# A change to a kernel

A Trainium2 kernel in raw Bass. Each change is traced through the code before it is run; then its result is given, and at the end why.

## The inputs

From the reference program:

~~~python
D_MODEL = 1024
BATCH = 1
SEQ = 256
DEPTH = 1
CHUNK = 64
N_META = 16
N_HEADS = 8
HEAD_DIM = 64
V_HEAD_DIM = 2 * HEAD_DIM
ATT_QK = N_HEADS * 2 * HEAD_DIM
ATT_V = N_HEADS * V_HEAD_DIM
CONV_CH = D_MODEL
CONV_K = 31
D_FF = 2816
FFN_CONV_K = 3
QB = 128
NEG_INF = -1e30
IN_COLS = 2 * ATT_QK + ATT_V + 2 * CONV_CH + 2 * D_MODEL
N_MEM = 256
EPS = 1e-6
NEG = -1e30
A_HEADS = 16
A_HEAD_DIM = 64
A_WIDTH = A_HEADS * A_HEAD_DIM
MOBA_BLOCK = 256
MOBA_TOPK = 3
MOBA_Q_CHUNK = 32
ROPE_THETA = 10000.0
B_HEADS = 8
B_KEY_DIM = 128
B_VAL_DIM = D_MODEL // B_HEADS
B_KEY_WIDTH = B_HEADS * B_KEY_DIM
B_VAL_WIDTH = B_HEADS * B_VAL_DIM
HGRN_CHUNK = 64
X_HEADS = 4
X_HEAD_DIM = D_MODEL // X_HEADS
FFN_HIDDEN = ((8 * D_MODEL + 3 * 256 - 1) // (3 * 256)) * 256
IN_WIDTHS = (A_WIDTH, A_WIDTH, A_WIDTH, B_KEY_WIDTH, B_KEY_WIDTH, B_VAL_WIDTH, B_VAL_WIDTH, D_MODEL, D_MODEL)
IN_WIDTH = A_WIDTH * 3 + B_KEY_WIDTH * 2 + B_VAL_WIDTH * 2 + D_MODEL * 2
def setup_inputs(seed=0):
    out = dict(first_inputs(seed))
    for name, value in second_inputs(seed + 1).items():
        if name != "x":
            out[name + "_2"] = value
    return out
def setup_inputs(seed=0):
    import zlib
    import numpy as np
    out = dict(_drawn_inputs(seed))
    spreads = {}
    factors = {'lambda_k1': 3.355,
     'lambda_q2': 3.542,
     'conv_dw_b': 3.691,
     'conv_ln_b': 6.857,
     'ffn_dw_b': 3.499,
     'norm_mix_g_2': 5.071,
     'hgrn_lb_logits_2': 3.103,
     'hgrn_norm_g_2': 8.0,
     'norm_x_g_2': 8.0,
     'norm_mem_g_2': 8.0,
     'norm_ffn_g_2': 16.42,
     'final_norm_g_2': 7.768}
    for name, (base, spread) in spreads.items():
        noise = np.random.default_rng([zlib.crc32(name.encode()), seed]).standard_normal(out[name].shape)
        drawn = base * np.exp(spread * noise) if base else spread * noise
        out[name] = __import__('jax').numpy.asarray(drawn.astype(out[name].dtype))
    for name, factor in factors.items():
        out[name] = (out[name] * factor).astype(out[name].dtype)
    return out
~~~

## The kernel

This version passes the check below. Parts that the changes do not touch are left out, as marked.

~~~python
from contextlib import ExitStack
import concourse.bass as bass
from concourse import mybir
F32 = mybir.dt.float32
F32R = mybir.dt.float32r
I32 = mybir.dt.int32
ALU = mybir.AluOpType
ACT = mybir.ActivationFunctionType
AX = mybir.AxisListType.X
P = 128
D = 1024
KB = D // P
SEQ = 256
META = 16
T1 = META + SEQ
LEAD = 2
Q0 = META - LEAD
TQ = T1 - Q0
# ... lines 19 to 21 left out
TAPS = 31
# ... lines 23 to 35 left out
TABLE = [
    ("norm_mix_w", KB), ("subln_w", 1), ("conv_dw_w", KB * TAPS), ("conv_dw_b", KB), ("conv_ln_w", KB),
# ... lines 38 to 43 left out
AT = {}
TABLE_W = 0
for _name, _w in TABLE:
    AT[_name] = TABLE_W
    TABLE_W += _w
PHASES = [
    ("heads1", 4, (0, 1, 2, 3, 0, 1, 2, 3), (2,) * 8),
    ("mem_v", 1, (0, 1, 2, 3), (2,) * 4),
# ... lines 52 to 58 left out
    ("heads2", 4, (0, 1, 2, 0, 1, 2, 1, 2), (2,) * 8),
    ("branch_a", 1, (0, 1, 2, 3), (2,) * 4),
    ("branch_b", 1, (0, 1, 2, 3), (2,) * 4),
    ("mix_out2", 1, (0, 1, 2, 3), (2,) * 4),
    ("cross_q", 1, (0, 1, 2, 3), (2,) * 4),
    ("cross_out", 1, (0, 1, 2, 3), (2,) * 4),
    ("up2", 5, (0, 1, 2, 3), (2,) * 4),
    ("up2_end", 1, (0, 1), (2,) * 2),
    ("down2", 2, (2, 3, 0, 1), (1,) * 4),
    ("down2_end", 1, (2, 3, 0), (1, 1, 4)),
]
SPLIT = ("heads1", "mem_v", "up1", "up1_end", "down1", "down1_end", "forget", "heads2", "mix_out2", "cross_q", "up2", "up2_end", "down2", "down2_end")
HIGH, LOW = 4, 6
# ... lines 72 to 78 stand in the diff
        chunk, done, landed, used = 0, 0, [0] * RING, [0] * 4
# ... lines 80 to 86 stand in the diff
            self.split_at[name] = split
            split += iters * len(slots) * (name in SPLIT) + SPARE * (name == "heads2")
            chunk += iters * len(slots)
            done += iters * sum(tiles)
            for s in slots:
                landed[s] += iters
            for b in banks:
                used[b] += iters
        self.chunks = chunk
    def landed(self, phase, i, c):
        _, _, landed, _, _, slots, _, _ = self.at[phase]
# ... lines 98 to 104 left out
    def done(self, phase, i, t):
        _, done, _, _, _, _, tiles, _ = self.at[phase]
        return i * sum(tiles) + (done + t + 1)
    def bank(self, phase, t):
        return self.at[phase][7][t]
    def before(self, phase, i, t):
        _, _, _, used, _, _, _, banks = self.at[phase]
        b = banks[t]
        return i * banks.count(b) + (1 + used[b] + banks[:t].count(b))
STREAM = Stream()
CREDITED = ("tile_read", "bank_full", "bank_read", "probs_ready", "level_ready", "decay_ready", "conv_ready", "act_ready")
INPUTS = {"mix1": 0, "mem": 1, "ffn1": 2, "mix2": 3, "mixed2": 4, "cross": 5, "ffn2": 6}
def credit(name):
    return 1 if name.startswith(CREDITED) else 0
BODY = {}
BODY[('tensor', 'heads1')] = {'kv_ready': 1, 'bank_read4': 4, 'probs_ready': 4, 'bank_read6': 4, 'bank_read7': 4}
BODY[('tensor', 'heads2')] = {'bank_read7': 4, 'khs_ready': 2, 'level_ready': 16, 'bank_read2': 2, 'bank_read3': 4, 'bank_read4': 4, 'probs_ready': 4, 'bank_read5': 4, 'bank_read6': 2}
# ... lines 122 to 128 stand in the diff
BODY[('vector', 'up2')] = {}
BODY[('gpsimd', 'up1')] = {'act_ready0': 2, 'hidden_high': 4, 'act_ready1': 2}
BODY[('gpsimd', 'heads2')] = {'decay_ready': 16}
BODY[('gpsimd', 'up2')] = {'hidden_high': 4}
class Tally:
    def __init__(self, engine):
        self.engine, self.base, self.inside, self.i, self.body = engine, {}, {}, None, {}
    def before(self, sem, k=1):
        v = self.now(sem)
        (self.base if self.i is None else self.inside)[sem.name] = \
            (self.base if self.i is None else self.inside).get(sem.name, 0 if self.i is not None else credit(sem.name)) + k
        return v
# ... lines 141 to 148 stand in the diff
    def enter(self, loop, i):
        self.i, self.loop, self.inside = i, loop, {}
        self.body = BODY.get((self.engine, loop), {})
    def leave(self, iters):
        check_body(self.engine, self.loop, self.inside, self.body)
        for name, k in self.inside.items():
            self.base[name] = self.base.get(name, credit(name)) + iters * k
        self.i = None
def check_body(engine, loop, found, stated):
    assert found == stated, (engine, loop, found)
def hold(eng, sem, value):
    if not (isinstance(value, int) and value <= 0):
        eng.wait_ge(sem, value)
def blocks_kernel(nc, a):
    ctx = ExitStack()
    with ctx:
# ... lines 165 to 170 left out
        def sem(name):
            return ctx.enter_context(nc.semaphore(name))
        ring = sb("ring", [P, RING, KB * CW])
        table = sb("table_sb", [P, TABLE_W])
        res = sb("res", [P, KB, T1])
        res2 = sb("res2", [P, KB, SEQ])
        xT = sb("xT", [P, KB, T1])
        sq = sb("sq", [P, KB, T1])
        k_mem = sb("k_mem", [P, KB, SEQ])
        v_mem = sb("v_mem", [P, 2, D])
        glu = sb("glu", [P, KB, TAPS - 1 + T1])
        conv = sb("conv", [P, KB, TQ])
        branch = sb("branch", [P, 3 * KB, TQ])
        gates, att = branch[:, 0:2 * KB, :], branch[:, 2 * KB:3 * KB, :]
        act = sb("act", [P, FT, SEQ])
        work = sb("work", [P, 4864])
        root = sb("root", [P, T1])
        rinv = sb("rinv", [P, T1])
        small = sb("small", [P, 96])
        parts = rounded("parts", [P, RING - HIGH, KB * CW], "ring", HIGH * KB * CW)
        x_high = rounded("x_high", [P, KB, T1], "xT")
        x_low = rounded("x_low", [P, KB, TQ], "glu")
        act_high = rounded("act_high", [P, FT, SEQ], "act")
        act_low = rounded("act_low", [P, FT, TQ], "branch")
        x_low1 = rounded("x_low1", [P, KB, T1], "act", KB * SEQ)
# ... lines 196 to 198 left out
        ps = ctx.enter_context(nc.psum_tensor("ps", [P, 8, 512], F32))
        def carve(region, at, *shape):
            n = 1
            for d in shape:
                n *= d
            flat = region[:, at:at + n]
            if len(shape) == 1:
                return flat
            if len(shape) == 2:
                return flat.rearrange("p (a b) -> p a b", b=shape[1])
            return flat.rearrange("p (a b c) -> p a b c", b=shape[1], c=shape[2])
        def col(name, j=0, n=1):
            return table[:, AT[name] + j:AT[name] + j + n] if isinstance(j, int) else \
                table[:, bass.ds(j + AT[name], n)]
        ones, ident = col("ones", 0, P), col("ident", 0, P)
        qT = carve(work, 0, 2, TQ)
        kT = carve(work, 516, 2, T1)
# ... lines 216 to 226 stand in the diff
        aM = carve(work, 256, HEADS, META)
        aMT = carve(work, 384, HEADS, LEAD)
        taps = carve(work, 0, 8, SEQ)
        silu_g = carve(work, 2048, 4, SEQ)
        actf = act[:, :, :].rearrange("p a b -> p (a b)")
        mem = carve(actf, 0, KB, SEQ)
        att_root = carve(actf, 2048, 2, 4 * TQ)
        vM = carve(actf, 4608, D)
        bT = conv_f = conv[:, :, :].rearrange("p a b -> p (a b)")
        bT = carve(conv_f, 0, HEADS, SEQ)
        gluf = glu[:, :, :].rearrange("p a b -> p (a b)")
        kh = carve(gluf, 0, HEADS, SEQ)
        attf = branch[:, :, :].rearrange("p a b -> p (a b)")[:, 2 * KB * TQ:3 * KB * TQ]
# ... lines 240 to 244 left out
        q_r = carve(work, 0, 2, SEQ)
        k_r = carve(work, 512, 2, SEQ)
        rope_t = carve(work, 1024, 2, SEQ)
        vA = carve(work, 1536, 2, CW)
        iN = carve(work, 2048, 2, CW)
        p2 = carve(work, 2560, 3 * P)
        p2T = carve(work, 2944, 3 * P)
        tanh_q = carve(work, 3328, 2, SEQ)
        qh = carve(work, 3840, 2, SEQ)
# ... lines 254 to 262 left out
        cos = carve(work, 4352, SEQ)
        sin = carve(work, 4608, SEQ)
        tanh_o = carve(actf, 4992, 2, SEQ)
        branch_t = carve(work, 0, 2, SEQ)
        head_root = carve(work, 512, 2, 4 * SEQ)
        rope_a, rope_b, rope_c = (carve(work, 3072 + SEQ * j, SEQ) for j in range(3))
# ... lines 269 to 271 left out
        pX = carve(work, 0, 2, SEQ)
        pXT = carve(work, 512, 2, SEQ)
        nmax, rsum, rden, coef = (small[:, 2 * j:2 * j + 2] for j in range(4))
        neg_lam, lam_t, sub_w = small[:, 8:9], small[:, 10:14], small[:, 14:15]
        m_max, m_sum = small[0:LEAD, 16:32], small[0:LEAD, 32:48]
        lb, one_lb, lb_t = small[:, 48:56], small[:, 56:64], small[:, 64:88]
        hgrn_g = small[:, 88:96]
        table_in, res_in, mem_in, pos_in, out_sent = (sem(n) for n in ("table_in", "res_in", "mem_in", "pos_in", "out_sent"))
        landed = [sem(f"chunk_landed{s}") for s in range(RING)]
        tile_done = sem("tile_done")
        tile_read = [sem(f"tile_read{b}") for b in range(4)]
        bank_full = {b: sem(f"bank_full{b}") for b in range(2, 8)}
        bank_read = {b: sem(f"bank_read{b}") for b in range(2, 8)}
        dve_step, act_step, pool_step = sem("dve_step"), sem("act_step"), sem("pool_step")
        consts_ready = sem("consts_ready")
        squared, rooted, normed = sem("squared"), sem("rooted"), sem("normed")
        max_ready, probs_ready = sem("max_ready"), sem("probs_ready")
        kv_ready = sem("kv_ready")
        conv_ready = sem("conv_ready")
        meta_shift, meta_exp, meta_probs, meta_T, meta_done = (sem(n) for n in ("meta_shift", "meta_exp", "meta_probs", "meta_T", "meta_done"))
        att_gated = sem("att_gated")
        centered, conv_root, conv_scaled, conv_act = (sem(n) for n in ("centered", "conv_root", "conv_scaled", "conv_act"))
        mixed = sem("mixed")
        tap0, gate_act = sem("tap0"), sem("gate_act")
        act_ready = [sem("act_ready0"), sem("act_ready1")]
        forget_ready, log_ready, cum_ready, lb_exp = sem("forget_ready"), sem("log_ready"), sem("cum_ready"), sem("lb_exp")
        angle_ready, rope_ready = sem("angle_ready"), sem("rope_ready")
        diff_ready, decay_ready, level_ready, khs_ready = (sem(n) for n in ("diff_ready", "decay_ready", "level_ready", "khs_ready"))
        hgrn_ready, tanh_ready = sem("hgrn_ready"), sem("tanh_ready")
        split_high, split_low = sem("split_high"), [sem("split_low0"), sem("split_low1")]
        x_high_ready, x_low_ready, hidden_high, hidden_low = (sem(n) for n in ("x_high_ready", "x_low_ready", "hidden_high", "hidden_low"))
        place_waited, diff_waited = sem("place_waited"), sem("diff_waited")
        def spread(x, width):
            return x.rearrange("p (j o) -> p j o", o=1).to_broadcast([x.shape[0], x.shape[1], width])
# ... lines 306 to 317 left out
        def _(sp):
            for k in range(0, KB, 2):
                sp.dma_start(res[:, k:k + 2, :], a["h_in"][:, k:k + 2, :]).then_inc(res_in, 16)
            for s in [*tile_read, *bank_full.values(), *bank_read.values(), probs_ready, level_ready, decay_ready, conv_ready, *act_ready]:
                sp.sem_inc(s, 1)
            last = [[] for _ in range(RING)]
            def load(phase, i, c, free):
                first, _, _, _, _, slots, _, _ = STREAM.at[phase]
                for sem_, value in free:
                    sp.wait_ge(sem_, value)
                sp.dma_start(ring[:, slots[c], :], a["weights"][i * len(slots) + (first + c)]).then_inc(landed[slots[c]], 16)
            def used(phase, i, c):
                if phase in SPLIT:
                    return [(split_low[0], STREAM.split(phase, i, c)), (split_low[1], STREAM.split(phase, i, c))]
                return [(tile_done, STREAM.done(phase, i, sum(STREAM.at[phase][6][:c + 1]) - 1))]
            for phase, iters, slots, tiles in PHASES:
# ... lines 334 to 342 left out
                for c in range(len(slots)):
                    last[slots[c]] = used(phase, iters - 1, c)
                    if phase == "branch_a" and c < SPARE:
                        last[slots[c]] += used("heads2", 3, 8 + c)
                    if phase in SPLIT:
                        done = STREAM.done(phase, iters - 1, sum(tiles[:c + 1]) - 1)
                        last[HIGH + STREAM.parity(phase, c)] = last[LOW + STREAM.parity(phase, c)] = [(tile_done, done)]
                if phase == "heads2":
                    last[X_SLOT] = [(tile_done, done)]
                    for slot in range(HIGH, RING):
                        last[slot] = last[slot] + used("heads2", 3, 9)
# ... lines 354 to 357 left out
        def _(pe):
            n = Tally("tensor")
            def tile(phase, i, t, moving, width, ready=None):
                b, c, e = STREAM.bank(phase, t), t // 2, t % 2
                slot = STREAM.at[phase][5][c]
                hold(pe, tile_read[b], STREAM.before(phase, i, t))
# ... lines 364 to 431 left out
            def split_chunk(phase, i, c, width, first=None, x_low=x_low):
                high, low = weight_parts(phase, c)
                banks = [STREAM.bank(phase, 2 * c + e) for e in range(2)]
                def products(es, w, x, begin=False, end=False, ready=None):
                    for k in range(KB):
                        if ready:
                            pe.wait_ge(ready, first + k + 1)
# ... lines 439 to 486 left out
                        split_tile("heads1", i, t, x_high, x_low1, TQ, Q0)
# ... lines 488 to 490 left out
                        split_tile("heads1", i, t, x_high, x_low1, T1)
                    else:
                        pe.wait_ge(x_low_ready, 2 * KB)
                        split_tile("heads1", i, t, mem_high, mem_low, SEQ)
# ... lines 495 to 520 left out
            def mem_v(t):
# ... lines 522 to 597 left out
            def rotate(i, src, t):
                hold(pe, bank_read[2], n.before(bank_read[2]))
                for b in range(2):
                    pe.wait_ge(tile_read[b], STREAM.before("heads2", i, t + b) + 1)
# ... lines 602 to 666 left out
            with pe.Fori(0, 4) as i:
                n.enter("heads2", i)
                def proj(t):
                    if t in (2, 3, 8, 9):
                        split_by_token("heads2", i, t, P * (t % 2), x_high, x_low2)
                    else:
                        split_tile("heads2", i, t, x_high, x_low2, SEQ)
# ... lines 674 to 708 left out
            for b in (2, 3):
                hold(pe, bank_read[b], n.now(bank_read[b]))
# ... lines 711 to 719 left out
            split_chunk("mix_out2", 0, 0, SEQ, first=INPUTS["mixed2"] * KB)
# ... lines 721 to 723 left out
            def scores_x(h):
# ... lines 725 to 727 left out
                pe.wait_ge(tile_read[b], STREAM.before("cross_q", 0, t) + 1)
# ... lines 729 to 741 left out
            def values_x(h):
                hold(pe, bank_read[5], n.now(bank_read[5]))
# ... lines 744 to 750 left out
            for h in range(4):
                split_chunk("cross_q", 0, h, SEQ, first=INPUTS["cross"] * KB if h == 0 else None)
# ... lines 753 to 762 left out
            hold(pe, bank_read[6], n.now(bank_read[6]))
# ... lines 764 to 768 left out
        def _(sc):
            n = Tally("scalar")
            def act_fn(out, src, fn, sem_, **kw):
                ins = sc.activation(out, src, fn, **kw)
                ins.then_inc(sem_, 1)
                n.before(sem_)
                return ins
            def copy_tile(phase, i, t, out, src, scale=1.0, fn=ACT.Copy):
                b = STREAM.bank(phase, t)
                sc.wait_ge(tile_done, STREAM.done(phase, i, t))
                sc.activation(out, src, fn, scale=scale).then_inc(tile_read[b], 1)
            def root_of_mean(bank, width, count, eps, out, sem_):
                sc.wait_ge(bank_full[bank], n.next(bank_full[bank]))
                sc.activation(out, ps[:, bank, 0:width], ACT.Sqrt, bias=col(eps), scale=1.0 / count).then_inc(sem_, 1)
# ... lines 783 to 790 left out
            def x_high_parts(dst, src, width, first):
                for k in range(KB):
                    sc.wait_ge(normed, first + k + 1)
                    sc.activation(dst[:, k, 0:width], src[:, k, 0:width], ACT.Copy).then_inc(x_high_ready, 1)
            sc.dma_start(table[:, :], a["table"]).then_inc(table_in, 16)
# ... lines 796 to 800 left out
            root_of_mean(4, T1, D, "eps6", root[:, :], rooted)
            sc.wait_ge(mem_in, 16)
            for k in range(KB):
                act_fn(k_mem[:, k, :], mem[:, k, :], ACT.Square, squared)
            x_high_parts(x_high, sq, T1, NORMS["mix1"] * KB)
            high_parts("heads1", 0, 0, None)
            high_parts("heads1", 0, 1, None)
            root_of_mean(4, SEQ, D, "eps6", root[:, 0:SEQ], rooted)
            x_high_parts(mem_high, k_mem, SEQ, NORMS["mem"] * KB)
            sc.wait_ge(consts_ready, 1)
            sc.activation(lam_t[:, 2:4], lam_t[:, 0:2], ACT.Exp).then_inc(lb_exp, 1)
            def exps1(u):
                width = META + P * (u % 2 + 1)
# ... lines 814 to 820 stand in the diff
                sc.wait_ge(bank_full[6], n.next(bank_full[6]))
                hold(sc, bank_full[7], n.now(bank_full[7]))
                sc.activation(a1M[0:META, :], ps[0:META, 6, 2 * P:3 * P], ACT.Copy)
                sc.activation(a1T[:, 0:P * (u % 2 + 1)], ps[:, 6, 0:P * (u % 2 + 1)], ACT.Copy).then_inc(bank_read[6], 1)
            def output1(i, u):
                h = u // 2
                sc.wait_ge(bank_full[7], n.next(bank_full[7]))
                sc.activation(att[:, i * 2 + h, LEAD + P * (u % 2):LEAD + P * (u % 2) + P], ps[:, 7, 0:P],
                              ACT.Copy).then_inc(bank_read[7], 1)
            with sc.Fori(0, 4) as i:
                n.enter("heads1", i)
                def ahead1(c):
                    high_parts("heads1", i, c + 2, STREAM.done("heads1", i, 2 * c + 1))
                def tanh1(t, out):
                    bk = STREAM.bank("heads1", t)
                    sc.wait_ge(tile_done, STREAM.done("heads1", i, t))
                    sc.activation(out, ps[:, bk, 0:out.shape[-1]], ACT.Tanh, scale=0.5).then_inc(tile_read[bk], 1)
                hold(sc, bank_full[4], n.before(bank_full[4], 4))
                for t in (0, 1):
                    copy_tile("heads1", i, t, qT[:, t, :], ps[:, STREAM.bank("heads1", t), 0:TQ], HD ** -0.5)
                ahead1(0)
                for t in (2, 3):
                    copy_tile("heads1", i, t, kT[:, t - 2, :], ps[:, STREAM.bank("heads1", t), 0:T1])
                ahead1(1)
                hold(sc, bank_full[7], n.now(bank_full[7]))
                copy_tile("heads1", i, 4, vN[:, 0, :], ps[:, STREAM.bank("heads1", 4), 0:CW])
                for t in range(4):
                    sc.wait_ge(tile_read[STREAM.bank("heads1", t)], STREAM.before("heads1", i, t) + 1)
                sc.activation(qM[:, bass.ds(i * 2, 2), :], qT[:, :, 0:LEAD], ACT.Copy)
                sc.activation(kM[:, bass.ds(i * 2, 2), :], kT[:, :, 0:META], ACT.Copy)
                sc.wait_ge(tile_done, STREAM.done("heads1", i, 5))
                bk = STREAM.bank("heads1", 5)
                sc.activation(vM[0:META, bass.ds(i * CW, CW)], ps[0:META, bk, CW:2 * CW], ACT.Copy)
                sc.activation(v_meta[0:META, :], ps[0:META, bk, CW:2 * CW], ACT.Copy).then_inc(kv_ready, 1)
                sc.activation(vN[:, 1, :], ps[:, bk, 0:CW], ACT.Copy).then_inc(tile_read[bk], 1)
                ahead1(2)
                exps1(0)
                hold(sc, tile_read[STREAM.bank("heads1", 9)], STREAM.before("heads1", i, 9))
                tanh1(6, tanh_b[:, 0, :])
                tanh1(7, tanh_b[:, 1, :])
                ahead1(3)
                turned1(0)
                exps1(1)
                ahead1(4)
                output1(i, 0)
                turned1(1)
                exps1(2)
                tanh1(10, gates[:, i * 2, :])
                tanh1(11, gates[:, i * 2 + 1, :])
                ahead1(5)
                output1(i, 1)
# ... lines 872 to 878 left out
                copy_tile("heads1", i, 14, k_mem[:, i * 2, :], ps[:, STREAM.bank("heads1", 14), 0:SEQ])
                output1(i, 3)
                copy_tile("heads1", i, 15, k_mem[:, i * 2 + 1, :], ps[:, STREAM.bank("heads1", 15), 0:SEQ])
# ... lines 882 to 885 left out
            sc.activation(sM[0:LEAD, :, :], sM[0:LEAD, :, :], ACT.Exp).then_inc(meta_exp, 1)
            def mem_v(t):
                copy_tile("mem_v", 0, t, v_mem[:, t % 2, t // 2 * CW:(t // 2 + 1) * CW],
                          ps[:, STREAM.bank("mem_v", t), 0:CW])
                if t in (1, 3):
                    high_parts("mem_v", 0, t // 2 + 2, STREAM.done("mem_v", 0, t))
            mem_v(0)
            mem_v(1)
            mem_v(2)
            sc.wait_ge(bank_full[6], n.next(bank_full[6]))
            sc.activation(aMT[0:META, :, :], ps[0:META, 6, 0:LEAD * HEADS].rearrange("p (h q) -> p h q", q=LEAD),
                          ACT.Copy).then_inc(meta_T, 1)
            mem_v(3)
            sc.wait_ge(bank_full[7], n.next(bank_full[7]))
            sc.activation(att[:, :, 0:LEAD], ps[:, 7, 0:LEAD * HEADS].rearrange("p (h q) -> p h q", q=LEAD),
                          ACT.Copy).then_inc(bank_read[7], 1)
            sc.wait_ge(bank_read[7], 1 + 4 * 4 + 1)
            for h in range(HEADS):
                act_fn(sq[:, h, 0:TQ], att[:, h, :], ACT.Square, squared)
                if h == 3:
                    mem_v(4)
            n.next(bank_full[4])
            for j in range(4):
                root_of_mean(4 + j, TQ, P, "eps6", att_root[:, 0, j * TQ:(j + 1) * TQ], bank_read[4 + j])
            mem_v(5)
            for j in range(4):
                root_of_mean(4 + j, TQ, P, "eps6", att_root[:, 1, j * TQ:(j + 1) * TQ], bank_read[4 + j])
            mem_v(6)
            mem_v(7)
            for k in range(KB):
                sc.wait_ge(centered, k + 1)
                act_fn(sq[:, k, 0:TQ], conv[:, k, :], ACT.Square, squared)
            n.next(bank_full[4])
            root_of_mean(5, TQ, D, "eps5", root[:, 0:TQ], bank_read[5])
            for k in range(KB):
                sc.wait_ge(conv_scaled, k + 1)
                sc.activation(conv[:, k, :], conv[:, k, :], ACT.Silu, scale=col("conv_ln_w", k),
                              bias=col("conv_ln_b", k)).then_inc(conv_act, 1)
# ... lines 924 to 932 left out
            def squares_of_sum(phase, src, then=None):
                for t in range(KB + 1):
# ... lines 935 to 937 left out
                    if t < KB:
                        b = STREAM.bank(phase, t)
                        sc.wait_ge(tile_read[b], STREAM.before(phase, 0, t) + 1)
                        act_fn(sq[:, t, 0:src(t).shape[-1]], src(t), ACT.Square, squared)
            squares_of_sum("mix_out1", lambda t: res[:, t, Q0:T1], "up1")
            root_of_mean(4, TQ, D, "eps6", root[:, 0:TQ], rooted)
            x_high_parts(x_high, sq, TQ, NORMS["ffn1"] * KB)
# ... lines 945 to 950 left out
            def ffn_taps(up, weights):
                def group(phase, i, j, g):
                    hold(sc, act_ready[g % 2], n.before(act_ready[g % 2], 2))
                    for e in range(4):
# ... lines 955 to 958 left out
                        act_fn(taps[:, 4 * (g % 2) + e, :], ps[:, bk, 0:SEQ], ACT.Identity, tap0,
                               scale=table[:, bass.ds(w * 3 + AT["ffn_dw_w"], 1)] if not isinstance(w, int) else col("ffn_dw_w", 3 * w),
                               bias=table[:, bass.ds(w + AT["ffn_dw_b"], 1)] if not isinstance(w, int) else col("ffn_dw_b", w))
                        if e == 1:
                            for x in range(2):
                                tx = 4 * (g % 2) * (phase == up) + x
                                sc.wait_ge(tile_read[STREAM.bank(phase, tx)], STREAM.before(phase, i, tx) + 1)
                                act_fn(silu_g[:, 2 * (g % 2) + x, :], taps[:, 4 * (g % 2) + x, :], ACT.Silu, gate_act)
# ... lines 967 to 976 left out
            def squares_after_down(down, src):
                for t in range(KB):
                    sc.wait_ge(tile_read[t // 2], STREAM.before(down + "_end", 0, t // 2) + 1)
                    act_fn(sq[:, t, 0:SEQ], src(t), ACT.Square, squared)
            def tables2():
# ... lines 982 to 985 left out
                sc.activation(lb_t[:, 0:16], lb_t[:, 0:16], ACT.Exp).then_inc(lb_exp, 1)
            down_high("down1", tables2)
            high_parts("forget", 0, 0, STREAM.done("down1_end", 0, 1))
            squares_after_down("down1", lambda t: res[:, t, META:T1])
# ... lines 990 to 996 left out
            for t in range(KB):
                copy_tile("forget", 0, t, bT[:, t, :], ps[:, STREAM.bank("forget", t), 0:SEQ], fn=ACT.Sigmoid)
                if t % 2 == 1:
                    c = t // 2
                    high_parts("forget" if c < 2 else "heads2", 0, c + 2 if c < 2 else c - 2, STREAM.done("forget", 0, t))
# ... lines 1002 to 1006 left out
            def decay(x):
                sc.wait_ge(diff_ready, n.next(diff_ready))
                reuse(x)
                sc.activation(el[:, x % 2, :], dl[:, x % 2, :], ACT.Exp).then_inc(decay_ready, 1)
            def cross_decay(i, h):
# ... lines 1012 to 1014 left out
                sc.activation(cross_e[:, 1, :], bh[:, P:SEQ], ACT.Exp).then_inc(decay_ready, 1)
# ... lines 1016 to 1027 left out
            def output2(i, s):
                sc.wait_ge(bank_full[6], n.now(bank_full[6]))
# ... lines 1030 to 1035 left out
            with sc.Fori(0, 4) as i:
                n.enter("heads2", i)
                def copy2(t, out, width=SEQ, **kw):
                    copy_tile("heads2", i, t, out, ps[:, STREAM.bank("heads2", t), 0:width], **kw)
                def ahead2(c):
                    high_parts("heads2", i, c + 2, STREAM.done("heads2", i, 2 * c + 1))
                def tanh2(t, out, sem_):
                    sc.wait_ge(tile_done, STREAM.done("heads2", i, t))
                    sc.activation(out, ps[:, STREAM.bank("heads2", t), 0:SEQ], ACT.Tanh, scale=0.5).then_inc(sem_, 1)
# ... lines 1045 to 1107 left out
            for sem_ in split_low:
                sc.wait_ge(sem_, STREAM.split("heads2", 3, 9))
# ... lines 1110 to 1117 left out
            def exps_x(h):
                sc.wait_ge(max_ready, n.next(max_ready))
                for blk in range(2):
                    ins = sc.activation(pX[:, blk, :], ps[:, 4, blk * SEQ:(blk + 1) * SEQ], ACT.Exp,
                                        bias=nmax[:, blk:blk + 1], accum_out=rsum[:, blk:blk + 1])
                ins.then_inc(bank_read[4], 1)
            def turned_x(h):
                sc.wait_ge(bank_full[5], n.next(bank_full[5]))
                hold(sc, bank_full[6], n.now(bank_full[6]))
# ... lines 1127 to 1156 left out
            def gates2(phase, i, g):
                for x in range(2):
                    t = 4 * (g % 2) * (phase == "up2") + x
                    bv = STREAM.bank(phase, t + 2)
                    hold(sc, tile_read[bv], STREAM.before(phase, i, t + 2))
                    b = STREAM.bank(phase, t)
                    sc.wait_ge(tile_done, STREAM.done(phase, i, t))
                    sc.activation(silu_g[:, 2 * (g % 2) + x, :], ps[:, b, 0:SEQ], ACT.Silu).then_inc(tile_read[b], 1)
# ... lines 1165 to 1174 left out
        def _(ve):
            n = Tally("vector")
            def step(ins):
                ins.then_inc(dve_step, 1)
                ve.wait_ge(dve_step, n.next(dve_step))
# ... lines 1180 to 1191 left out
            ve.memset(glu[:, :, 0:TAPS - 1], 0.0)
            norm(T1, lambda k: res[:, k, :], lambda k: sq[:, k, :], "norm_mix_w", 1)
            x_low_parts(x_low1, sq, x_high, T1, "mix1")
# ... lines 1195 to 1197 left out
            step(ve.reduce_sum(lam_t[:, 0:1], lam[:, 0:HD], AX))
            ve.reduce_sum(lam_t[:, 1:2], lam[:, 2 * HD:3 * HD], AX).then_inc(consts_ready, 1)
            cw = col("conv_dw_w", 0, KB * TAPS)
            step(ve.tensor_scalar(cw, cw, 0.5, None, ALU.mult))
            step(ve.tensor_scalar(sub_w, col("subln_w"), 1.0 - LAMBDA_INIT, None, ALU.mult))
            norm(SEQ, lambda k: mem[:, k, :], lambda k: k_mem[:, k, :], "norm_mem_g_2", 2)
            x_low_parts(mem_low, k_mem, mem_high, SEQ, "mem")
            ve.wait_ge(lb_exp, 1)
            step(ve.tensor_tensor(neg_lam, lam_t[:, 3:4], lam_t[:, 2:3], ALU.subtract))
            step(ve.tensor_scalar(neg_lam, neg_lam, -LAMBDA_INIT, None, ALU.add))
            def maxima1(u):
                width = META + P * (u % 2 + 1)
                ve.wait_ge(bank_full[4], n.next(bank_full[4]))
                step(ve.memset(ps[0:CHUNK, 4:6, width - CHUNK:width], NEG))
                ve.tensor_reduce(nmax, ps[:, 4:6, 0:width], AX, ALU.max, negate=True).then_inc(max_ready, 1)
            def combine1(u):
# ... lines 1214 to 1223 stand in the diff
                ve.wait_ge(tile_read[g], STREAM.before("heads1", i, 6 + h) + 1)
# ... lines 1225 to 1274 stand in the diff
                top = m_max[:, m * HEADS:(m + 1) * HEADS]
# ... lines 1276 to 1289 stand in the diff
                  .then_inc(centered, 1)
            def gate_heads(g):
                heads = att[:, 4 * g:4 * g + 4, :].rearrange("p h t -> p (h t)")
                r_g = att_root[:, g, :]
                step(ve.reciprocal(r_g, r_g))
                step(ve.scalar_tensor_tensor(heads, heads, sub_w, r_g, ALU.mult, ALU.mult))
                ve.scalar_tensor_tensor(heads, gates[:, 4 * g:4 * g + 4, :].rearrange("p h t -> p (h t)"), 1.0, heads,
                                        ALU.add, ALU.mult).then_inc(att_gated, 1)
            ve.wait_ge(bank_read[7], 1 + 4 * 4 + 1 + 2)
            gate_heads(0)
            ve.wait_ge(bank_read[5], 1 + 2 + 1)
            step(ve.reciprocal(rinv[:, 0:TQ], root[:, 0:TQ]))
            for k in range(KB):
                ve.tensor_tensor(conv[:, k, :], conv[:, k, :], rinv[:, 0:TQ], ALU.mult).then_inc(conv_scaled, 1)
            gate_heads(1)
            ve.wait_ge(att_gated, 2)
            for t in range(KB):
                b = STREAM.bank("conv_out", t)
                ve.wait_ge(tile_done, STREAM.done("conv_out", 0, t))
                ve.scalar_tensor_tensor(xT[:, t, 0:TQ], gates[:, KB + t, :], 1.0, ps[:, b, 0:TQ], ALU.add, ALU.mult)\
                  .then_inc(tile_read[b], 1)
                ve.wait_ge(tile_read[b], STREAM.before("conv_out", 0, t) + 1)
                ve.tensor_tensor(xT[:, t, 0:TQ], xT[:, t, 0:TQ], att[:, t, :], ALU.add).then_inc(mixed, 1)
            def add_tiles(phase, dst, width, then=None):
                for t in range(KB + 1):
# ... lines 1315 to 1317 left out
                    if t < KB:
                        b = STREAM.bank(phase, t)
                        ve.wait_ge(tile_done, STREAM.done(phase, 0, t))
                        ve.scalar_tensor_tensor(dst(t), ps[:, b, 0:width], HALF[phase], dst(t), ALU.mult, ALU.add)\
                          .then_inc(tile_read[b], 1)
# ... lines 1323 to 1332 left out
            add_tiles("mix_out1", lambda t: res[:, t, Q0:T1], TQ, "up1")
            norm(TQ, lambda k: res[:, k, Q0:T1], lambda k: sq[:, k, 0:TQ], "norm_ffn_w", 3)
            x_low_parts(x_low, sq, x_high, TQ, "ffn1")
# ... lines 1336 to 1340 left out
            def group1(phase, i, j, g):
                for e in range(4):
# ... lines 1343 to 1345 left out
                    acc = taps[:, 4 * (g % 2) + e, :]
                    def tap(k):
                        return table[:, bass.ds(w * 3 + (AT["ffn_dw_w"] + k), 1)] if not isinstance(w, int) else \
                            col("ffn_dw_w", 3 * w + k)
                    ve.wait_ge(tap0, n.next(tap0))
                    step(ve.scalar_tensor_tensor(acc, ps[:, b, 1:SEQ + 1], tap(1), acc, ALU.mult, ALU.add))
                    ve.scalar_tensor_tensor(acc, ps[:, b, 2:SEQ + 2], tap(2), acc, ALU.mult, ALU.add)\
                      .then_inc(tile_read[b], 1)
                    if e >= 2:
                        ve.wait_ge(tile_read[b], STREAM.before(phase, i, t) + 1)
                        ve.wait_ge(gate_act, n.next(gate_act))
                        ve.tensor_tensor(branch[:, j + (e - 2), 0:SEQ], silu_g[:, 2 * (g % 2) + e - 2, :], acc, ALU.mult)\
# ... lines 1358 to 1366 left out
            def add_down(down, dst):
                for b in range(4):
                    ve.wait_ge(tile_done, STREAM.done(down + "_end", 0, 2 + b))
                    ve.tensor_tensor(dst(b), ps[:, b, :].rearrange("p (t s) -> p t s", s=SEQ), dst(b), ALU.add)\
                      .then_inc(tile_read[b], 1)
            def tables1():
# ... lines 1373 to 1376 left out
                step(ve.tensor_scalar(turns, ang, 0.15915494309189535, MAGIC, ALU.mult, ALU.add))
                step(ve.tensor_scalar(turns, turns, -MAGIC, None, ALU.add))
                for part in TWO_PI:
                    step(ve.scalar_tensor_tensor(ang, turns, -part, ang, ALU.mult, ALU.add))
                ve.tensor_scalar(sin, ang, -PI_IN, PI_IN, ALU.max, ALU.min).then_inc(angle_ready, 1)
                step(ve.tensor_scalar(ang, ang, 1.5707963267948966, None, ALU.add))
                step(ve.tensor_scalar(over, ang, 3.141592653589793, -6.283185307179586, ALU.is_gt, ALU.mult))
                step(ve.tensor_tensor(ang, ang, over, ALU.add))
# ... lines 1385 to 1390 left out
                step(ve.tensor_tensor(lb_t[:, 16:24], lb_t[:, 0:8], lb_t[:, 8:16], ALU.add))
                step(ve.reciprocal(lb_t[:, 16:24], lb_t[:, 16:24]))
                step(ve.tensor_tensor(lb, lb_t[:, 0:8], lb_t[:, 16:24], ALU.mult))
                step(ve.tensor_scalar(one_lb, lb, -1.0, 1.0, ALU.mult, ALU.add))
# ... lines 1395 to 1397 left out
            add_down("down1", lambda b: res[:, 2 * b:2 * b + 2, META:T1])
            norm(SEQ, lambda k: res[:, k, META:T1], lambda k: res2[:, k, :], "norm_final_w", 4)
# ... lines 1400 to 1403 left out
            for t in range(KB):
                b = STREAM.bank("forget", t)
                ve.wait_ge(tile_read[b], STREAM.before("forget", 0, t) + 1)
                step(ve.tensor_scalar(bT[:, t, :], bT[:, t, :], one_lb[:, t:t + 1], lb[:, t:t + 1], ALU.mult, ALU.add))
                step(ve.tensor_scalar(kh[:, t, :], bT[:, t, :], -KEY_SCALE, KEY_SCALE, ALU.mult, ALU.add))
                ve.tensor_scalar(bT[:, t, :], bT[:, t, :], LOG_MIN, None, ALU.max).then_inc(forget_ready, 1)
                if t % 2 == 1:
                    low_v("forget" if t < 4 else "heads2", 0, t // 2 + 2 if t < 4 else t // 2 - 2)
            ve.wait_ge(log_ready, 1)
            with ve.Fori(0, HEADS) as i:
                n.enter("cumulate", i)
                for half in range(2):
                    part = bT[:, i, half * P:half * P + P]
                    ins = ve.tensor_tensor_scan(part, ones, part, 0.0, ALU.mult, ALU.add)
                ins.then_inc(cum_ready, 1)
# ... lines 1419 to 1435 left out
            def place(l, bank, at, sem_):
                m = LEVELS[l]
                ve.sem_inc(place_waited, 1)
                ins = ve.copy_predicated(halves(diag, m)[:, :, 1, :], masks[:, l, :].rearrange("p (b m) -> p b m", m=m),
                                         ps[:, bank, at:at + P].rearrange("p (b m) -> p b m", m=m))
                ins.then_inc(sem_, 1)
# ... lines 1442 to 1459 left out
            def rope2(x, bank):
# ... lines 1461 to 1464 left out
                ve.tensor_tensor(x, x, rope_t, ALU.add).then_inc(bank_read[bank], 1)
            def maxima2(j):
# ... lines 1467 to 1470 left out
                ve.tensor_reduce(nmax[:, 0:1], ps[:, 4, 0:P], AX, ALU.max, negate=True).then_inc(max_ready, 1)
                ve.tensor_reduce(nmax[:, 1:2], ps[:, 4, P:3 * P], AX, ALU.max, negate=True).then_inc(max_ready, 1)
            def normalise2():
# ... lines 1474 to 1476 left out
                ve.tensor_scalar(p2[:, P:3 * P], p2[:, P:3 * P], rden[:, 1:2], None, ALU.mult).then_inc(probs_ready, 1)
            def silu2(i, t, x, tanh, out):
                b = STREAM.bank("heads2", t)
                ve.wait_ge(tanh_ready, n.next(tanh_ready))
                ve.scalar_tensor_tensor(out, tanh, 1.0, ps[:, b, 0:SEQ], ALU.add, ALU.mult).then_inc(tile_read[b], 1)
# ... lines 1482 to 1486 left out
            with ve.Fori(0, 4) as i:
# ... lines 1488 to 1491 left out
                ve.wait_ge(tile_read[1], STREAM.before("heads2", i, 1) + 1)
# ... lines 1493 to 1533 left out
            def gate_a(ts):
                for t in ts:
                    b = STREAM.bank("branch_a", t)
                    ve.wait_ge(tile_done, STREAM.done("branch_a", 0, t))
                    ve.scalar_tensor_tensor(xT[:, t, 0:SEQ], gates[:, t, 0:SEQ], 1.0, ps[:, b, 0:SEQ], ALU.add, ALU.mult)\
                      .then_inc(tile_read[b], 1)
# ... lines 1540 to 1554 left out
            for t in range(KB):
                b = STREAM.bank("branch_b", t)
                ve.wait_ge(tile_done, STREAM.done("branch_b", 0, t))
                ve.scalar_tensor_tensor(branch_t[:, t % 2, :], gates[:, KB + t, 0:SEQ], 1.0, ps[:, b, 0:SEQ], ALU.add, ALU.mult)\
                  .then_inc(tile_read[b], 1)
                ve.wait_ge(tile_read[b], STREAM.before("branch_b", 0, t) + 1)
                ve.tensor_tensor(sq[:, t, 0:SEQ], xT[:, t, 0:SEQ], branch_t[:, t % 2, :], ALU.add).then_inc(mixed, 1)
# ... lines 1562 to 1573 left out
            for h in range(4):
# ... lines 1575 to 1580 left out
                ve.tensor_scalar(pX[:, 1, :], pX[:, 1, :], rden[:, 1:2], None, ALU.mult).then_inc(probs_ready, 1)
# ... lines 1582 to 1584 left out
            def group2(phase, i, j, g):
                for x in range(2):
                    t = 4 * (g % 2) * (phase == "up2") + x
                    b, bg = STREAM.bank(phase, t + 2), STREAM.bank(phase, t)
                    ve.wait_ge(tile_read[bg], STREAM.before(phase, i, t) + 1)
                    ve.wait_ge(tile_done, STREAM.done(phase, i, t + 2))
                    ve.tensor_tensor(branch[:, j + x, 0:SEQ], silu_g[:, 2 * (g % 2) + x, :], ps[:, b, 0:SEQ], ALU.mult)\
                      .then_inc(tile_read[b], 1)
# ... lines 1593 to 1604 left out
        def _(gp):
# ... lines 1606 to 1637 left out
            def made2(phase, i, g):
                for t in (4 * g + 2, 4 * g + 3):
                    gp.wait_ge(tile_read[STREAM.bank(phase, t)], STREAM.before(phase, i, t) + 1)
# ... lines 1641 to 1754 left out
~~~

## The check

Each version is built for the chip and then run in the instruction-level simulator with its race detector on. The run must end, and the outputs must be finite and agree with the reference within bounds. A version can fail by a data race, a semaphore race, a deadlock, NaN or inf, wrong values, a read of memory that it has not written, or a refusal by the build. The simulator fills memory that was never written with NaN and refuses most reads of bytes that still belong to an earlier tile.

## Change 1, to the kernel above

~~~diff
--- before.py
+++ after.py
@@ -72,7 +72,8 @@
 X_SLOT = 3
 SPARE = 2
 HALF_CHUNK = KB * P
-TWO_BANKS = ("heads2",)
+BANKS = {"heads1": (0, 1, 2) * 5 + (1,), "mem_v": (0, 1, 2, 0, 1, 2, 0, 1), "heads2": (0, 1) * 8}
+CONV_BANK = 3
 class Stream:
     def __init__(self):
         self.at, self.split_at, split = {}, {}, 0
@@ -80,7 +81,7 @@
         for name, iters, slots, tiles in PHASES:
             banks = []
             if not name.startswith("down"):
-                banks = [t % (2 if name in TWO_BANKS else 4) for t in range(sum(tiles))]
+                banks = list(BANKS.get(name, [t % 4 for t in range(sum(tiles))]))
             elif name.endswith("end"):
                 banks = [0, 1, 2, 3]
             self.at[name] = (chunk, done, tuple(landed), tuple(used), iters, slots, tiles, banks)
@@ -122,7 +123,7 @@
 BODY[('scalar', 'heads1')] = {'bank_full4': 4, 'max_ready': 4, 'probs_ready': 4, 'bank_full6': 4, 'bank_full7': 4}
 BODY[('scalar', 'up1')] = {'act_ready0': 2, 'tap0': 8, 'gate_act': 4, 'act_ready1': 2}
 BODY[('scalar', 'heads2')] = {'bank_full7': 4, 'diff_ready': 14, 'level_ready': 16, 'bank_full4': 4, 'max_ready': 8, 'bank_full3': 4, 'bank_full5': 4, 'bank_full6': 4}
-BODY[('vector', 'heads1')] = {'bank_full4': 4, 'dve_step': 78, 'bank_read4': 4, 'bank_full6': 4, 'conv_ready': 2}
+BODY[('vector', 'heads1')] = {'bank_full4': 4, 'dve_step': 79, 'bank_read4': 4, 'bank_full6': 4, 'conv_ready': 2}
 BODY[('vector', 'up1')] = {'tap0': 8, 'dve_step': 8, 'gate_act': 4}
 BODY[('vector', 'cumulate')] = {}
 BODY[('vector', 'heads2')] = {'tanh_ready': 4, 'decay_ready': 16, 'bank_full2': 2, 'dve_step': 24, 'bank_full7': 4, 'bank_read7': 4, 'bank_full3': 4, 'bank_read3': 2, 'bank_full4': 4, 'bank_read4': 4}
@@ -141,8 +142,8 @@
     def next(self, sem, k=1):
         self.before(sem, k)
         return self.now(sem)
-    def now(self, sem):
-        v = self.base.get(sem.name, credit(sem.name))
+    def now(self, sem, but=0):
+        v = self.base.get(sem.name, credit(sem.name)) - but
         if self.i is not None:
             v = self.i * self.body.get(sem.name, 0) + (v + self.inside.get(sem.name, 0))
         return v
@@ -216,11 +217,11 @@
         vN = carve(work, 1060, 2, CW)
         v_meta = carve(work, 1572, CW)
         tanh_b = carve(work, 2596, 2, T1)
-        E1 = carve(work, 3140, 2, T1)
+        lead_t = carve(work, 3140, LEAD, 2, TAPS)
+        lead_s = carve(work, 3140 + 2 * LEAD * TAPS, 2, LEAD)
         a1 = carve(work, 3684, T1)
         a1T = carve(work, 3956, 2 * P)
         a1M = carve(work, 4212, P)
-        conv_odd = carve(work, 4340, TQ)
         qM = carve(work, 4598, HEADS, LEAD)
         kM = carve(work, 4614, HEADS, META)
         sM = carve(work, 0, 2 * HEADS, META)
@@ -814,7 +815,7 @@
                 sc.wait_ge(max_ready, n.next(max_ready))
                 hold(sc, probs_ready, n.before(probs_ready))
                 for m in range(2):
-                    ins = sc.activation(E1[:, m, 0:width], ps[:, 4 + m, 0:width], ACT.Exp, bias=nmax[:, m:m + 1],
+                    ins = sc.activation(ps[:, 4 + m, 0:width], ps[:, 4 + m, 0:width], ACT.Exp, bias=nmax[:, m:m + 1],
                                         accum_out=rsum[:, m:m + 1])
                 ins.then_inc(bank_read[4], 1)
             def turned1(u):
@@ -1214,10 +1215,10 @@
                 width = META + P * (u % 2 + 1)
                 ve.wait_ge(bank_read[4], n.next(bank_read[4]))
                 step(ve.reciprocal(rden, rsum))
-                step(ve.tensor_tensor(coef[:, 0:1], rden[:, 1:2], neg_lam, ALU.mult))
+                step(ve.tensor_scalar(coef[:, 0:1], rden[:, 1:2], neg_lam, None, ALU.mult))
                 hold(ve, bank_full[6], n.before(bank_full[6]))
-                step(ve.tensor_scalar(a1[:, 0:width], E1[:, 0, 0:width], rden[:, 0:1], None, ALU.mult))
-                ve.scalar_tensor_tensor(a1[:, 0:width], E1[:, 1, 0:width], coef[:, 0:1], a1[:, 0:width],
+                step(ve.tensor_scalar(a1[:, 0:width], ps[:, 4, 0:width], rden[:, 0:1], None, ALU.mult))
+                ve.scalar_tensor_tensor(a1[:, 0:width], ps[:, 5, 0:width], coef[:, 0:1], a1[:, 0:width],
                                         ALU.mult, ALU.add).then_inc(probs_ready, 1)
             def glu1(i, h):
                 b, g = STREAM.bank("heads1", 8 + h), STREAM.bank("heads1", 6 + h)
@@ -1225,50 +1226,54 @@
                 ve.wait_ge(tile_done, STREAM.done("heads1", i, 8 + h))
                 ve.scalar_tensor_tensor(glu[:, i * 2 + h, TAPS - 1:TAPS - 1 + T1], tanh_b[:, h, :], 1.0,
                                         ps[:, b, 0:T1], ALU.add, ALU.mult).then_inc(tile_read[b], 1)
-            def conv1(j, first=0, end=TAPS):
-                def w(k):
-                    return table[:, bass.ds(j * TAPS + (AT["conv_dw_w"] + k), 1)]
-                def u(k):
-                    return glu[:, j, Q0 + k:Q0 + k + TQ]
-                sums = [conv[:, j, :], conv_odd]
-                if first == 0:
-                    hold(ve, conv_ready, n.now(conv_ready))
-                    ve.tensor_scalar(sums[0], u(0), w(0), table[:, bass.ds(j + AT["conv_dw_b"], 1)], ALU.mult, ALU.add)\
-                      .then_inc(dve_step, 1)
-                    n.next(dve_step)
-                    ve.tensor_scalar(sums[1], u(1), w(1), None, ALU.mult).then_inc(dve_step, 1)
-                else:
-                    n.before(dve_step, -1)
-                for k in range(max(first, 2), end):
-                    ve.wait_ge(dve_step, n.now(dve_step))
-                    ve.scalar_tensor_tensor(sums[k % 2], u(k), w(k), sums[k % 2], ALU.mult, ALU.add).then_inc(dve_step, 1)
-                    n.next(dve_step)
-                ve.wait_ge(dve_step, n.next(dve_step))
+            def conv_lead(j):
+                w = table[:, bass.ds(j * TAPS + AT["conv_dw_w"], 2 * TAPS)].rearrange("p (t k) -> p t k", k=TAPS)
+                for l in range(LEAD):
+                    ins = ve.tensor_tensor(lead_t[:, l, :, :], glu[:, bass.ds(j, 2), Q0 + l:Q0 + l + TAPS], w, ALU.mult)
+                step(ins)
+                step(ve.reduce_sum(lead_s, lead_t.rearrange("p l t k -> p t l k"), AX))
+                bias = table[:, bass.ds(j + AT["conv_dw_b"], 2)]
+                step(ve.tensor_tensor(conv[:, bass.ds(j, 2), 0:LEAD], lead_s, spread(bias, LEAD), ALU.add))
+            def conv_taps(j, first, end):
+                for k in range(first, end):
+                    for h in range(2):
+                        w = table[:, bass.ds((j + h) * TAPS + (AT["conv_dw_w"] + k), 1)]
+                        u = glu[:, j + h, META + k:META + k + SEQ]
+                        acc = ps[:, CONV_BANK, h * SEQ:(h + 1) * SEQ]
+                        if k == 0:
+                            hold(ve, conv_ready, n.now(conv_ready))
+                            ve.tensor_scalar(acc, u, w, table[:, bass.ds(j + (h + AT["conv_dw_b"]), 1)], ALU.mult, ALU.add)\
+                              .then_inc(dve_step, 1)
+                            n.before(dve_step)
+                        elif k < TAPS - 1:
+                            ve.wait_ge(dve_step, n.now(dve_step, 1))
+                            ve.scalar_tensor_tensor(acc, u, w, acc, ALU.mult, ALU.add).then_inc(dve_step, 1)
+                            n.before(dve_step)
+                        else:
+                            ve.wait_ge(dve_step, n.now(dve_step, 1 - h))
+                            ve.scalar_tensor_tensor(conv[:, j + h, LEAD:TQ], u, w, acc, ALU.mult, ALU.add)\
+                              .then_inc(conv_ready, 1)
                 if end == TAPS:
-                    ve.tensor_tensor(sums[0], sums[0], sums[1], ALU.add).then_inc(conv_ready, 1)
-                    n.before(conv_ready)
-            def pair1(i):
-                maxima1(0)
-                combine1(0)
-                maxima1(1)
-                combine1(1)
-                glu1(i, 0)
-                glu1(i, 1)
-                ve.wait_ge(tile_read[STREAM.bank("heads1", 9)], STREAM.before("heads1", i, 9) + 1)
-                conv1(i * 2, 0, 8)
-                maxima1(2)
-                combine1(2)
-                conv1(i * 2, 8, 16)
-                maxima1(3)
-                combine1(3)
-                conv1(i * 2, 16, TAPS)
+                    n.before(conv_ready, 2)
+            def pair1(i, taps):
+                taps(0, 15)
+                for u in range(4):
+                    maxima1(u)
+                    taps(15 + 4 * u, 16 + 4 * u)
+                    combine1(u)
+                    if u == 1:
+                        glu1(i, 0)
+                        glu1(i, 1)
+                    taps(16 + 4 * u, 19 + 4 * u)
             n.next(bank_full[4], 2)
+            pair1(0, lambda first, end: None)
             with ve.Fori(0, 3) as i:
                 n.enter("heads1", i)
-                pair1(i)
-                conv1(i * 2 + 1)
+                ve.wait_ge(tile_read[STREAM.bank("heads1", 9)], STREAM.before("heads1", i, 9) + 1)
+                conv_lead(i * 2)
+                pair1(i + 1, lambda first, end: conv_taps(i * 2, first, end))
                 n.leave(3)
-            pair1(3)
+            ve.wait_ge(tile_read[STREAM.bank("heads1", 9)], STREAM.before("heads1", 3, 9) + 1)
             ve.wait_ge(bank_full[4], n.next(bank_full[4]))
             for m in range(2):
                 s_m = ps[0:LEAD, 4 + m, 0:HEADS * META].rearrange("p (h k) -> p h k", k=META)
@@ -1276,14 +1281,15 @@
                 step(ve.tensor_reduce(top, s_m, AX, ALU.max))
                 ve.tensor_tensor(sM[0:LEAD, m * HEADS:(m + 1) * HEADS, :], s_m, spread(top, META), ALU.subtract)\
                   .then_inc(meta_shift, 1)
-            conv1(7, 0, 10)
+            conv_lead(6)
+            conv_taps(6, 0, 5)
             ve.wait_ge(meta_exp, 1)
             step(ve.reduce_sum(m_sum, sM[0:LEAD, :, :], AX))
             step(ve.reciprocal(m_sum, m_sum))
             step(ve.tensor_tensor(sM[0:LEAD, :, :], sM[0:LEAD, :, :], spread(m_sum, META), ALU.mult))
             ve.scalar_tensor_tensor(aM[0:LEAD, :, :], sM[0:LEAD, HEADS:, :], neg_lam[0:LEAD, :], sM[0:LEAD, 0:HEADS, :],
                                     ALU.mult, ALU.add).then_inc(meta_probs, 1)
-            conv1(7, 10, TAPS)
+            conv_taps(6, 5, TAPS)
             ve.wait_ge(bank_full[4], n.next(bank_full[4], 3))
             for k in range(KB):
                 ve.scalar_tensor_tensor(conv[:, k, :], ps[:, 4, 0:TQ], -1.0 / D, conv[:, k, :], ALU.mult, ALU.add)\
~~~

### Trace

1. The hunks in order.
 - `BANKS` gives heads1 the tile banks (0,1,2)×5 then 1, gives mem_v 0,1,2,0,1,2,0,1, and leaves heads2 on 0,1. `CONV_BANK = 3` sets PSUM bank 3 aside.
 - The vector heads1 `dve_step` constant goes from 78 to 79.
 - `Tally.now` gains `but`.
 - `E1` and `conv_odd` leave `work`; `lead_t` and `lead_s` enter at 3140.
 - `exps1` writes its exponentials back into `ps[:, 4 + m]`.
 - `combine1` reads PSUM banks 4 and 5, and `coef` becomes a tensor_scalar.
 - `conv1` becomes `conv_lead` plus `conv_taps`, with a PSUM accumulator in bank 3.
 - `pair1` is peeled once in front of the vector loop, and the loop convolves the previous trip's pair.
 - The tail uses `conv_lead(6)` and `conv_taps(6, ...)`.

2. The bank map by hand. Heads1 tiles 0 to 15 fall in banks 0,1,2,0,1,2,0,1,2,0,1,2,0,1,2,1. Bank 0 holds tiles 0, 3, 6, 9, 12 (five). Bank 1 holds 1, 4, 7, 10, 13, 15 (six). Bank 2 holds 2, 5, 8, 11, 14 (five). That is 16 tiles, which matches `sum(tiles)`. The two tiles of a chunk, 2c and 2c+1, always differ; the last pair is 2 and 1. `list(...)` keeps `.count` and slicing working in `before`.

3. `dve_step` per trip of the vector loop. `maxima1` steps once, so four times. `combine1` steps three times (reciprocal, coef, scaling), so 12. `conv_lead` steps three times. `conv_taps` counts taps 0 to 29 on two halves, 60. The sum is 4 + 12 + 3 + 60 = 79, the new constant. `conv_ready` counts 2 through `n.before(conv_ready, 2)`. `check_body` is met.

4. `conv_taps` waits. For k=1, h=0, `now(dve_step, 1)` leaves one increment out: the half-1 write of k=0 may be pending, while the half-0 write precedes it on the strict FIFO of the vector engine. At k=30, h=0 waits with `but` 1 and h=1 with `but` 0, since tap 30 does not count. A `maxima1` or `combine1` placed between taps only adds waited steps. The spacing holds.

5. Operand rules. ScalarE writes fp32 to PSUM in `exps1`, which the Trainium skill's PSUM page allows for 4-byte dtypes. `scalar_tensor_tensor(acc, u, w, acc)` has one tensor input in PSUM (`acc`); `u` and `w` lie in SBUF. `combine1` likewise has one PSUM tensor per instruction. Legal.

6. Work space. `lead_t` takes 2·2·31 = 124 words from 3140 and `lead_s` four more, up to 3268, below `a1` at 3684. `conv_lead` writes all of `lead_t` before reducing it, and `lead_s` before adding it. This closes.

7. Can PE overwrite banks 4 and 5 while `combine1(u)` reads them? `bank_read[4]` is incremented by `exps1`, before the vector reads. Whether the next scores also follow `probs_ready` is decided by PE lines that are left out (495 to 520). This stays open as a possible race.

8. Every fixed use of a bank number, or of a neighbour in a bank, must be retried against the new map. `glu1(i, 0)`: tile 8 in bank 2, gate tile 6 in bank 0. `glu1(i, 1)`: tile 9 in bank 0, gate tile 7 in bank 1. These use `STREAM.bank` with matching `before` values and stay consistent.

9. The scalar heads1 body holds `hold(sc, tile_read[STREAM.bank("heads1", 9)], STREAM.before("heads1", i, 9))` and only then runs `tanh1(6, tanh_b[:, 0, :])` and `tanh1(7, ...)`. Its job is to keep `tanh_b` until the previous trip's `glu1` has read it. Which reads does it ask for now? `before` returns `i * banks.count(b) + (1 + used[b] + banks[:t].count(b))`.
 - Old map: tile 9 was in bank 1, with tiles 1 and 5 before it. At i=0 the value was 1 + 0 + 2 = 3. Both reads, `copy_tile(1)` and the `vN[:, 1, :]` copy of tile 5, stand earlier on the scalar queue.
 - New map: tile 9 is in bank 0, and `banks[:9].count(0)` is 3, for tiles 0, 3 and 6. Heads1 is the first phase, so `used[0]` is 0. At i=0 the value is 4.

10. Who brings `tile_read[0]` to 4? SP's credit gives 1. `copy_tile("heads1", i, 0, ...)` gives 2. `copy_tile("heads1", i, 3, ...)` gives 3. The fourth increment belongs to tile 6 and comes from `tanh1(6, ...)`, through `.then_inc(tile_read[bk], 1)` with bk = 0. That activation is issued on the same scalar stream, directly after the hold.

11. Can another engine supply the missing increment? Later bank-0 tiles are 9 and 12. Vector's `glu1(i, 1)` increments bank 0 for tile 9, but it first waits for `tile_done` of tile 9. PE's own `hold(pe, tile_read[b], STREAM.before(phase, i, t))` for tile 9 needs the same 4. `glu1` also needs the tanh of tiles 6 and 7. Tile 12 needs 5. SP adds its credit once. Nothing reaches 4 without `tanh1(6)`, so the scalar engine stops at the hold on the first trip. Vector then stops in `glu1(0, 0)`, which waits for tile 6's read, and PE starves behind the unread tiles.

12. Does another trip rescue it? At i=1 the value would be 5 + 4 = 9, again including that trip's tile 6, but the first trip never ends. Scalar instructions issue in order from one stream, so the later `tanh1(6)` cannot overtake the wait.

13. The rest in brief. mem_v avoids bank 3, so the tail `conv_taps(6, ...)` keeps that bank to itself through the mem_v phase. Left-out scalar lines 872 to 878 come after the stopped hold and cannot undo it.

14. Weighing. The reuse of banks 4 and 5 might race, but the deciding PE lines are left out. The bank-0 hold is certain on every schedule: it waits for 4 while the only source of the fourth increment is the next activation behind it. The forecast is a deadlock in the first heads1 trip.

Verdict before the run: it deadlocks (chance of passing: 3 in 100).

### Result

The version deadlocked.

~~~text
DeadlockException: Deadlock detected!
simulate(): machine quiescent with 44 timeline(s) still parked — deadlock:
  core 0 I-1011: parked on SemWait { wait: SyncWait { sync_type: semaphore, id: 114, ant_name: Some("tile_read0"), wait_mode: sem_ge_reg, wait_value: None, wait_reg: Some("PE_tmp_1008") }, receive_overhead_ns: 29 }
  core 0 I-1028: par
~~~

## Trying a fix

Steps 9 to 11 found it. The cut message's I-1011 is PE, by PE_tmp_1008, parked on tile_read0, likely tile 9's wait for 4. The scalar hold must ask only for reads before tile 6: 3 on trip 0, later including the previous glu1.

~~~diff
--- before.py
+++ after.py
@@ -857,5 +857,5 @@
                 ahead1(2)
                 exps1(0)
-                hold(sc, tile_read[STREAM.bank("heads1", 9)], STREAM.before("heads1", i, 9))
+                hold(sc, tile_read[STREAM.bank("heads1", 6)], STREAM.before("heads1", i, 6))
                 tanh1(6, tanh_b[:, 0, :])
                 tanh1(7, tanh_b[:, 1, :])
~~~

Bank 0 reaches 5i + 3 through the credit, earlier trips and this trip's tiles 0 and 3, all read before the hold. From trip 1 the count includes the previous tile 9, so `tanh_b` stays protected, and tile 6's increment follows the wait. No count or space changes. The open risk is step 7: PE may refill banks 4 and 5 while `combine1` reads them. Hidden lines decide that, so passing is only moderately likely. Chance of passing: 60 in 100.

The patched version passed the check.

The run confirms that the deadlock is gone and that no race over banks 4 and 5 was raised; the patched version was not run on a chip. The patch cures the fault. The hold probably adds no order of its own: `tanh1(6)` already waits for tile 6's `tile_done`, which follows PE's hold for the same count if `split_tile`, whose lines are left out, holds as the printed `tile` does. The printed part of the message shows PE's wait and not the scalar engine's; the count from the printed lines and the one-line patch bear out the scalar hold. That PE was parked at tile 9 is a guess at left-out lines, marked "likely".

## Why change 1 failed

A wait cannot need an increment that is issued behind it on its own engine; the rule comes from the code. In the original kernel the line was safe because tile 9 was in bank 1 and tile 6 in bank 2, so its count did not include `tanh1(6)`. The Trainium skill's hang page lists unsatisfiable semaphore waits as a hang cause, so a chip would hang too (not run).

The trace in hindsight. Steps 9 and 10 decided it. Step 11 is false where it says "Vector then stops in `glu1(0, 0)`"; `pair1` calls `glu1` only after `combine1(1)`, whose `bank_read[4]` wait needs `exps1(1)`, queued behind the stopped hold. Vector therefore stops no later than `combine1(1)`. The cause is unaffected. Step 7's doubt about banks 4 and 5 rested on left-out PE lines. The patched version has the same `combine1` and `exps1` lines and raised no race in the simulator, which does not settle the chip.

To carry over. When a change remaps tiles to banks, recompute every wait that names one tile's bank and count, and check that no increment it needs is issued behind it on the same engine, or waits on another engine for work that is.
